# Modulated block: windowed attention, gated linear recurrence, output projection and gated FFN

A Trainium2 kernel in Tile, and a series of changes to it. Each change is traced through the code, then its result is given.

The kernel runs one modulated layer over 2176 tokens in phases that hand data on through DRAM scratch such as h2s, acts and x2s. In the projection and FFN products each fp32 operand is split into a high and a low F32R part, so such a product is three TensorE matmuls accumulated in PSUM, and ScalarE, VectorE and GpSimd make the splits and the elementwise work. Phase3a does the output projection and second norm one token tile per turn; phase4 forms gate and up products from seven half-size products per weight pair over three token chunks; phase5 does the down projection in two halves of 17 units. A call to store only queues a write, and the next step() issues it on nc.sync. Tiles of one tag share bufs slots, a slot comes free when every access to its earlier tile is done, and semaphores for tile dependencies are generated from the order in which the code makes the accesses.

## The inputs

The reference program's inputs, by name, type and shape:

~~~text
x_prompt: float32 [1, 128, 1024]
x_sample: float32 [1, 2048, 1024]
cache_k: float32 [1, 1, 128, 8, 64]
cache_v: float32 [1, 1, 128, 8, 64]
state_lru: float32 [1, 1, 2, 512]
c: float32 [1, 1024]
c_ctx: float32 [1024]
w_mod: float32 [1, 1024, 6144]
b_mod: float32 [1, 6144]
norm1: float32 [1, 1024]
norm2: float32 [1, 1024]
w_in: float32 [1, 1024, 2560]
w_out: float32 [1, 1024, 1024]
rpb: float32 [1, 8, 15, 31]
conv_w: float32 [1, 4, 512]
conv_b: float32 [1, 512]
lru_a: float32 [1, 2, 512]
lru_wr: float32 [1, 2, 8, 64, 64]
lru_br: float32 [1, 2, 512]
lru_wi: float32 [1, 2, 8, 64, 64]
lru_bi: float32 [1, 2, 512]
w_gate: float32 [1, 1024, 2816]
w_up: float32 [1, 1024, 2816]
w_down: float32 [1, 2816, 1024]
norm_final: float32 [1024]
~~~

## The kernel

This version passes the check below. Parts that the changes do not touch are left out, as marked.

~~~python
from contextlib import ExitStack
import concourse.bass as bass
import concourse.tile as tile
from concourse import mybir
F32 = mybir.dt.float32
F32R = mybir.dt.float32r
BF16 = mybir.dt.bfloat16
AF = mybir.ActivationFunctionType
OP = mybir.AluOpType
PSUM = bass.MemoryType.PSUM
DRAM = bass.MemoryType.DRAM
D = 1024
NTOK = 2176
NT = 17
KT = 8
NFF = 22
EPS = 1e-6
NEG = -1e30
P_C, P_N1, P_N2, P_CW, P_CB, P_LA, P_BR, P_BI, P_ST, NP = 0, 16, 24, 32, 48, 52, 60, 68, 76, 84
ROWS = [(0, 12, 4, 0), (4, 16, 0, 1), (12, 16, 0, 1), (20, 12, 0, 2)]
COLS = [(0, 24, 8, 0), (8, 32, 0, 1), (24, 32, 0, 1), (40, 24, 0, 2)]
UPCHUNKS = [list(range(6, 12)), list(range(12, 17)), list(range(0, 6))]
T_ROWS = [12, 16, 12]
T_COLS = [24, 32, 24]
def mask_offsets():
    off, o = {}, 0
    for rt in range(3):
        for ct in range(3):
            off[rt, ct] = o
            o += T_ROWS[rt] * T_COLS[ct]
    return off, o
MOFF, MW = mask_offsets()
def f32(ap):
    return ap.bitcast(F32)
def spans(tiles, i, j):
# ... lines 36 to 45 left out
class Body:
    def __init__(self, tc, A):
        self.tc, self.nc, self.A = tc, tc.nc, A
        self.late = []
    def pool(self, name, side=None, space=None):
        kw = dict(name=name, bufs=1, reuse_waits="tile")
        if side is not None:
            kw["side"] = side
        if space is not None:
            kw["space"] = space
            if space == DRAM:
                kw.pop("reuse_waits")
        return self.tc.alloc_tile_pool(**kw)
    def store(self, dst, src):
        self.late.append((dst, src))
    def step(self):
        for dst, src in self.late:
            self.nc.sync.dma_start(dst, src)
        self.late = []
    def b1(self):
        return self.ps.tile([128, 512], F32, name="b1", bufs=4)
    def b2(self):
        return self.ps.tile([128, 1024], F32, name="b2", bufs=2)
    def mm(self):
        return self.ps.tile([128, 512], F32, name="mm", bufs=4)
    def ax(self):
        return self.ps.tile([128, 512], F32, name="ax", bufs=4)
    def split(self, hi, lo, src, he, le):
        if he == "act":
            self.nc.scalar.activation(hi, src, AF.Copy)
        elif he == "dve":
            self.nc.vector.tensor_copy(hi, src)
        else:
            self.nc.gpsimd.tensor_scalar(hi, src, 1.0, 0.0, op0=OP.mult, op1=OP.add)
        e = self.nc.vector if le == "dve" else self.nc.gpsimd
        e.tensor_sub(lo, src, f32(hi))
    def weight(self, pool, src, tag, rawtag, bufs, he, le, rawbufs=2, width=1024):
        raw = pool.tile([128, width], F32, name=rawtag, bufs=rawbufs)
        self.nc.sync.dma_start(raw, src)
        hi = pool.tile([128, width], F32R, name=tag + "h", bufs=bufs)
        lo = pool.tile([128, width], F32R, name=tag + "l", bufs=bufs)
        self.split(hi, lo, raw, he, le)
        return hi, lo
    def rstd(self, pool, x, junk):
        nc = self.nc
        ss = pool.tile([128, 4], F32, name="ss", bufs=3)
        nc.scalar.activation(junk, x, AF.Square, accum_out=ss[:, 0:1])
        nc.gpsimd.tensor_scalar(ss[:, 1:2], ss[:, 0:1], 1.0 / D, EPS, op0=OP.mult, op1=OP.add)
        nc.gpsimd.tensor_tensor(ss[:, 2:3], ss[:, 1:2], self.mhalf, op=OP.pow)
        return ss[:, 2:3]
    def setup(self):
# ... lines 97 to 100 left out
        self.qh = dp.tile([4, 128, NTOK], F32R, name="qh_s")
        self.ql = dp.tile([4, 128, NTOK], F32R, name="ql_s")
        self.ks = dp.tile([8, 128, 2304], F32R, name="ks_s")
        self.vr = dp.tile([2048, 512], F32, name="vr_s")
        self.vs = dp.tile([4, 8, 128, 512], F32, name="vs_s")
        self.vctx = dp.tile([128, 512], F32, name="vctx_s")
        self.lrs = dp.tile([4, 128, 4, NTOK], F32, name="lrs_s")
        self.mix = dp.tile([8, 128, NTOK], F32, name="mix_s")
        self.x2s = dp.tile([NT, 128, D], F32, name="x2_s")
        self.acts = dp.tile([NFF, 128, NTOK], F32, name="act_s")
        self.gs = dp.tile([4, 1024], F32, name="g_s")
        self.h2s = dp.tile([8, 128, NTOK], F32, name="h2_s")
        self.tzs = dp.tile([8, 128, 512], F32, name="tz_s")
        self.prm = cp.tile([128, NP], F32, name="prm")
        nc.sync.dma_start(self.prm, A["prm"])
        self.ident = cp.tile([128, 128], F32, name="ident")
        nc.sync.dma_start(self.ident, A["ident"])
        self.mhalf = cp.tile([128, 1], F32, name="mhalf")
        nc.vector.memset(self.mhalf, -0.5)
        self.A1 = cp.tile([128, 8, 2], F32, name="A1")
        self.B1 = cp.tile([128, 8, 2], F32, name="B1")
        self.A2 = cp.tile([128, 8, 2], F32, name="A2")
        self.B2 = cp.tile([128, 8, 2], F32, name="B2")
        self.st = cp.tile([128, 8], F32, name="st")
        self.bstate = cp.tile([128, 4], F32, name="bstate")
        self.c8 = cp.tile([128, 8], F32, name="c8")
        self.nc8 = cp.tile([128, 8], F32, name="nc8")
        self.c16 = cp.tile([128, 8], F32, name="c16")
        self.carry = cp.tile([128, 4], F32, name="carry")
        self.sc = cp.tile([128, 8, 32], F32, name="sc")
    def silu_c(self):
        nc = self.nc
        nc.vector.memset(self.sc, 0.0)
        for r in range(2):
            nc.scalar.activation(self.sc[:, :, r], self.prm[:, P_C + 8 * r:P_C + 8 * r + 8], AF.Silu)
    def adaln_load(self, b, k, wp):
        t = []
        for h in range(2):
            wm = wp.tile([128, 1024], F32, name="wm", bufs=4)
            self.nc.sync.dma_start(wm, self.A["w_mod"][128 * k:128 * k + 128,
                                                       2048 * b + 1024 * h:2048 * b + 1024 * h + 1024])
            t.append(wm)
        return t
    def adaln_part(self, ps, wm, k, first, last):
        for g in range(4):
            self.nc.tensor.matmul(ps[32 * g:32 * g + 32, :], self.sc[:, k, :],
                                  wm[g // 2][:, 512 * (g % 2):512 * (g % 2) + 512], start=first, stop=last)
    def adaln_steps(self, b, wp, ep, M):
        bm = ep.tile([128, 640], F32, name="eg", bufs=3)[:, :512]
# ... lines 150 to 169 left out
    def columns(self, M):
        t = self.ax()
        for j in range(4):
            self.nc.tensor.transpose(t[:, 128 * j:128 * j + 128], M[:, 128 * j:128 * j + 128], self.ident)
        return t.rearrange("p (j g r) -> p j g r", j=4, g=4)
    def shift_cols(self, dst, t, g0):
        for g in range(2):
            self.nc.vector.tensor_copy(dst[:, 4 * g:4 * g + 4, :], t[:, :, g0 + g, 0:2])
    def scale_cols(self, dst, t, g0, norm):
        for g in range(2):
            n = self.prm[:, norm + 4 * g:norm + 4 * g + 4]
            self.nc.vector.scalar_tensor_tensor(dst[:, 4 * g:4 * g + 4, :], t[:, :, g0 + g, 0:2], 1.0,
                                                n[:, :, None].to_broadcast([128, 4, 2]),
                                                op0=OP.add, op1=OP.mult)
    def keep_row(self, i, M, g0, r):
        for h in range(2):
            row = 32 * (g0 + h) + r
            self.store(self.gs[i:i + 1, 512 * h:512 * h + 512], M[row:row + 1, :])
    def grow(self, dst, i):
        s = self.gs[i:i + 1, :]
        self.nc.sync.dma_start(dst, bass.AP(tensor=s.tensor, offset=s.offset, ap=[[0, 128], [1, D]]))
    def decay(self, wp):
        nc = self.nc
        a = self.prm[:, P_LA:P_LA + 8]
        e = wp.tile([128, 8], F32, name="dk_e")
        z = wp.tile([128, 8], F32, name="dk_z")
        z2 = wp.tile([128, 8], F32, name="dk_z2")
        s = wp.tile([128, 8], F32, name="dk_s")
# ... lines 198 to 216 left out
    def normed(self, xp, x, bufs):
        xh = xp.tile([128, D], F32, name="xh", bufs=bufs)
        rs = self.rstd(xp, x, xh)
        self.nc.vector.tensor_scalar(xh, x, rs, None, op0=OP.mult)
        return xh
    def transposed(self, xh, psum, evac):
        for i in range(2):
            t = psum()
            for k in range(4):
                self.nc.tensor.transpose(t[:, 128 * k:128 * k + 128],
                                         xh[:, 512 * i + 128 * k:512 * i + 128 * k + 128], self.ident)
            evac(4 * i, t.rearrange("p (k n) -> p k n", k=4))
    def modulate_steps(self, xh, dst, Am, Bm, r, psum):
        nc = self.nc
        parts = []
        self.transposed(xh, psum, lambda k, t: parts.append((k, t)))
        yield
        for k, t in parts:
            nc.vector.tensor_mul(dst[:, k:k + 4], t, Am[:, k:k + 4, r:r + 1].to_broadcast([128, 4, 128]))
        nc.gpsimd.tensor_add(dst, dst, Bm[:, :, r:r + 1].to_broadcast([128, KT, 128]))
    def phase1(self):
# ... lines 238 to 243 left out
        self.Mg = hp.tile([128, 512], F32, name="Mg")
# ... lines 245 to 247 left out
        R, W = {}, {}
        def raw_weights(i):
            if i < len(seq):
                R[i] = wp.tile([128, 1024], F32, name="wr", bufs=3)
                nc.sync.dma_start(R[i], A["win"][seq[i]])
        def weights(i):
            if i < len(seq):
                hi = wp.tile([128, 1024], F32R, name="wh", bufs=3)
                lo = wp.tile([128, 1024], F32R, name="wl", bufs=3)
                self.split(hi, lo, R.pop(i), "dve", "gp")
                W[i] = hi, lo
        def load_x(t):
            x = xp.tile([128, D], F32, name="x", bufs=2)
            nc.sync.dma_start(x, A["x"][128 * t:128 * t + 128, :])
            return x
        self.silu_c()
        hf = xp.tile([128, KT, 640], F32, name="hf")
        M0 = ep.tile([128, 640], F32, name="eg", bufs=3)[:, :512]
        bm = ep.tile([128, 640], F32, name="eg", bufs=3)[:, :512]
        ps = self.ax()
        xt, wm, xh = {}, {}, {}
        def turn0(t):
            x = xt.pop(t)
            rs = self.rstd(xp, x, xp.tile([128, D], F32, name="xh", bufs=1))
            nc.vector.tensor_scalar(x, x, rs, None, op0=OP.mult)
            self.transposed(x, self.mm, lambda i, z: nc.scalar.activation(
                hf[:, i:i + 4, 128 * t:128 * t + 128], z, AF.Copy))
        def load_w(k):
            wm[k] = self.adaln_load(0, k, xp)
# ... lines 277 to 301 left out
        self.gwh = lp.tile([128, 16, 128], F32R, name="gwh")
        self.gwl = lp.tile([128, 16, 128], F32R, name="gwl")
        graw = []
        for i in range(2):
            graw.append(xp.tile([128, 1024], F32, name="wm", bufs=4))
            nc.sync.dma_start(graw[i], A["gw"][i])
        def gate_weights(i):
            self.split(self.gwh[:, 8 * i:8 * i + 8].rearrange("p a b -> p (a b)"),
                       self.gwl[:, 8 * i:8 * i + 8].rearrange("p a b -> p (a b)"), graw[i], "act", "gp")
        def cached_keys():
            ck = ep.tile([128, 640], F32, name="eg", bufs=3)[:, :512]
            nc.sync.dma_start(ck, A["ckT"])
            ckh = ep.tile([128, 640], F32R, name="eh", bufs=2)[:, :512]
            ckl = ep.tile([128, 640], F32R, name="el", bufs=2)[:, :512]
            self.split(ckh, ckl, ck, "act", "dve")
            for p in range(4):
                self.store_k(p, ckh[:, 128 * p:128 * p + 128], ckl[:, 128 * p:128 * p + 128], 2048, 128)
        def split_chunk(c):
            n = 640 if c == 0 else 512
            hi, lo = [], []
            for k in range(KT):
                h = hp.tile([128, 640], F32R, name=f"hh{k}")
                l = hp.tile([128, 640], F32R, name=f"hl{k}")
# ... lines 325 to 338 left out
        for c in range(4):
# ... lines 340 to 356 left out
            if c < 3:
                xl, xs = [], []
                for j, t in enumerate(chunks[c + 1]):
# ... lines 360 to 362 left out
                    def turn(xs=xs, j=j, c=c):
                        if j == 0:
                            hfs[c + 1] = xp.tile([128, KT, 640], F32, name="hf")
                        hfn = hfs[c + 1]
                        g = self.modulate_steps(xs.pop(0), hfn[:, :, 128 * j:128 * j + 128], self.A1, self.B1, 0,
                                                self.ax)
                        next(g)
                        xs.append(g)
# ... lines 371 to 393 left out
            if c == 3:
                def early():
                    xp.release()
                    self.att_early()
                def early_b():
                    lp.release()
                    self.att_more()
# ... lines 401 to 430 left out
                    def pend(c=c, vps=vps, m=m):
                        if m == 3:
                            for j, t in enumerate(chunks[c]):
                                self.v_out(ep, t, vps[j])
# ... lines 435 to 463 left out
    def toeplitz(self, h, qrs):
        r = self.A["rpb"]
        for qr in qrs:
            src = bass.AP(tensor=r.tensor, offset=r.offset + h * 23 * 47 + (7 - qr) * 47,
                          ap=[[1, 16], [47, 16], [1, 32]])
            self.nc.sync.dma_start(self.tzs[h, 16 * qr:16 * qr + 16].rearrange("p (i j) -> p i j", j=32), src)
    def q_out(self, ep, c, m, ps, pcs):
        nc = self.nc
        qh = ep.tile([128, 640], F32R, name="eh", bufs=2)
        ql = ep.tile([128, 640], F32R, name="el", bufs=2)
        qf = ep.tile([128, 640], F32, name="eg", bufs=3)
# ... lines 475 to 490 left out
    def store_k(self, m, h, l, col, n):
        nc = self.nc
        d = f32(self.ks[2 * m:2 * m + 2].rearrange("h p c -> (h p) c"))
        s = slice(col, col + n)
        hs = d[0:64, s]
        self.store(bass.AP(tensor=hs.tensor, offset=hs.offset, ap=[[192 * 2304, 2], [2304, 64], [1, n]]),
                          f32(h))
        self.store(d[64:192, s], f32(l))
    def k_out(self, ep, c, m, ps, pcs):
        nc = self.nc
        kh = ep.tile([128, 640], F32R, name="eh", bufs=2)
        kl = ep.tile([128, 640], F32R, name="el", bufs=2)
# ... lines 503 to 505 left out
        if c == 0:
            kc = ep.tile([128, 128], F32, name="kc")
# ... lines 508 to 513 left out
    def v_out(self, ep, t, ps):
        nc = self.nc
        v = ep.tile([128, 640], F32, name="eg", bufs=3)[:, :512]
# ... lines 517 to 522 left out
    def v_window(self, G, w):
        c0, wc = COLS[w][:2]
        src = self.vr.rearrange("(r c) d -> r c d", c=64)[4 * G:4 * G + 4, c0:c0 + wc]
        self.nc.sync.dma_start(self.vs[w, G, 0:4 * wc].rearrange("(r c) d -> r c d", c=wc), src)
    def xb_out(self, lp, c, m, ps, pcs):
        nc = self.nc
        x = lp.tile([128, 648], F32, name=f"xb{m}")
# ... lines 530 to 543 left out
        if c < 3:
            h = lp.tile([128, 4], F32, name=f"halo{m}", bufs=2)
            nc.vector.tensor_copy(h, last)
            self.halo[m] = h
    def y_out(self, ep, c, m, ps, pcs, n):
        nc = self.nc
        g = ep.tile([128, 640], F32, name="eg", bufs=3)
        for p, (i, j) in zip(ps, pcs):
            nc.scalar.activation(g[:, i:j], p[:, :j - i], AF.Gelu_apprx_tanh)
        s0 = 0 if c == 0 else 128 + 512 * c
        self.store(self.lrs[m, :, 3, s0:s0 + n], g[:, :n])
    def lru(self, c, m):
# ... lines 556 to 563 left out
        xc = lp.tile([128, 640], F32, name="xc", bufs=2)
# ... lines 565 to 573 left out
        xh = lp.tile([128, 640], F32R, name="xch")
        xl = lp.tile([128, 640], F32R, name="xcl")
# ... lines 576 to 578 left out
        def products(d, g):
            wi = (m * 2 + d) * 2 + g
            ps[g] = []
            for i, j in pcs:
                p = self.ax()
                for n, (a, b) in enumerate(((self.gwh, xh), (self.gwh, xl), (self.gwl, xh))):
                    nc.tensor.matmul(p[:, :j - i], a[:, wi, :], b[:, i:j], start=(n == 0), stop=(n == 2))
                ps[g].append(p)
        def sigmoids(d, g):
            dst = lp.tile([128, 640], F32, name="rg" if g == 0 else "ig", bufs=2)
            (rt if g == 0 else it)[d] = dst
            col = (P_BR if g == 0 else P_BI) + 4 * d + m
            for p, (i, j) in zip(ps[g], pcs):
                nc.scalar.activation(dst[:, i:j], p[:, :j - i], AF.Sigmoid, bias=prm[:, col:col + 1])
        def inputs(d):
            nc.gpsimd.tensor_mul(it[d][:, :L], it[d][:, :L], xc[:, :L])
# ... lines 595 to 604 left out
        for d in range(2):
            col = 4 * d + m
            a = at[d] = lp.tile([128, 640], F32, name="ag", bufs=2)
            nc.scalar.activation(a[:, :L], rt[d][:, :L], AF.Exp, scale=self.c8[:, col:col + 1])
            s = lp.tile([128, 640], F32, name="sg", bufs=2)
# ... lines 610 to 620 left out
        h = lp.tile([128, 640], F32, name="sg", bufs=2)
# ... lines 622 to 635 left out
    def backward(self, bp):
# ... lines 637 to 639 left out
        T = {}
        def load(i):
            if i < len(seq):
                m, s0, n = seq[i]
                T[i] = bp.tile([128, 4, 512], F32, name="bk", bufs=3)
                nc.sync.dma_start(T[i][:, :, :n], self.lrs[m, :, :, s0:s0 + n])
# ... lines 646 to 664 left out
    def split_wo(self, pool, raw, k):
        h = pool.tile([128, D], F32R, name=f"woh{k}")
        l = pool.tile([128, D], F32R, name=f"wol{k}")
        self.split(h, l, raw, "act", "dve")
        self.wo[k] = (h, l)
    def att_early(self):
# ... lines 671 to 673 left out
        self.msk = tp.tile([128, MW], BF16, name="msk")
        nc.sync.dma_start(self.msk, A["msk"])
        self.vc = tp.tile([128, 512], F32, name="vc")
        nc.sync.dma_start(self.vc, A["cv"])
        self.vx = tp.tile([128, 512], F32, name="vx")
        nc.sync.dma_start(self.vx, self.vctx)
    def att_more(self):
        self.te = self.pool("attb", side="right")
        self.load_bias(0)
        self.load_rows(0, 0)
    def load_bias(self, p):
        for h in range(2):
            T = self.TZ[p, h] = self.te.tile([128, 16, 32], F32, name="tz", bufs=4)
            self.nc.sync.dma_start(T.rearrange("p i j -> p (i j)"), self.tzs[2 * p + h])
    def load_keys(self, p):
        for h in range(2):
            k = self.K[p, h] = self.ta.tile([128, 2304], F32R, name=f"k{h}", bufs=2)
            self.nc.sync.dma_start(f32(k), f32(self.ks[2 * p + h]))
    def load_rows(self, p, rb):
# ... lines 693 to 695 left out
        for h in range(2):
            q = self.Q[p, rb, h] = tp.tile([128, 512], F32R, name=f"q{h}", bufs=3)
# ... lines 698 to 700 left out
        q = self.Q2[p, rb] = tp.tile([128, 512], F32R, name="q2", bufs=3)
        nc.sync.dma_start(f32(q[:, :nq]), f32(self.ql[p, :, c0:c0 + nq]))
        if not ctx:
            row0, nr = ROWS[rb][:2]
            for G in range(row0 // 4, (row0 + nr) // 4):
                if (p, G) not in self.V:
                    v = self.V[p, G] = tp.tile([128, 4, 128], F32, name="vg", bufs=9)
# ... lines 708 to 710 left out
    def phase2(self):
# ... lines 712 to 719 left out
        bts = [tp.tile([128, 640], F32, name=f"bt{i}") for i in range(4)]
# ... lines 721 to 745 left out
        def geom(blk):
            p, rb, cb = blk
            if rb == 4:
                return 512, 0, 128
            nr, wc = ROWS[rb][1], COLS[cb][1]
            return 512 - nr * wc, nr // 4, 4 * wc
        P, SM, PT, T2 = {}, {}, {}, {}
        def scores(u):
# ... lines 754 to 761 left out
            S = self.b2()
# ... lines 763 to 771 left out
            P[u] = tp.tile([128, 640], F32, name="pt", bufs=5)
            SM[u] = tp.tile([128, 4], F32, name="sm", bufs=6)
# ... lines 774 to 776 left out
        def probs(u):
            off = geom(u[0])[0]
            x, sm = P[u][:, off:640], SM[u]
            nc.scalar.activation(x, x, AF.Exp, bias=sm[:, 0:1], scale=-1.0, accum_out=sm[:, 1:2])
            nc.vector.reciprocal(sm[:, 2:3], sm[:, 1:2])
            nc.gpsimd.tensor_scalar(x, x, sm[:, 2:3], 0.0, op0=OP.mult, op1=OP.add)
        def probs_T(u):
# ... lines 784 to 786 left out
            T = PT[u] = tp.tile([128, 640], F32, name="pT", bufs=4)
# ... lines 788 to 801 left out
        def values(blk):
            p, rb, cb = blk
            off, ng, w4 = geom(blk)
            O = self.b1()
            T = [PT.pop((blk, h)) for h in range(2)]
# ... lines 807 to 815 left out
            if (p, rb) not in MO:
                MO[p, rb] = tp.tile([128, 512], F32, name="mo", bufs=3)
# ... lines 818 to 826 left out
        def rest():
            yield from self.backward(bp)
            nc.sync.dma_start(A["st"], self.st)
            yield
            ks, raw = (4, 5, 6, 7, 0), {}
            for i in range(len(ks) + 1):
                if i < len(ks):
                    raw[i] = bp.tile([128, 4, 512], F32, name="bk", bufs=3)[:, 0:2].rearrange("p a b -> p (a b)")
                    nc.sync.dma_start(raw[i], A["w_out"][128 * ks[i]:128 * ks[i] + 128, :])
                if i:
                    self.split_wo(self.wop, raw.pop(i - 1), ks[i - 1])
                yield
        rest = rest()
        units = [(b, h) for b in blocks for h in range(2)]
        nu = len(units)
        LA = 3
        done, opened = None, False
        for i in range(nu + LA + 1):
            self.step()
            for j in ((0, 1, 2) if i == 0 else (i + 2,)):
                if j < nu:
                    bias(*units[j])
            if i < nu:
                (p, rb, cb), h = units[i]
                if h == 0 and cb == 0:
                    if rb == 0:
                        self.load_rows(p, 1)
                        self.load_rows(p, 2)
                    elif rb == 1 and p < 3:
                        self.load_bias(p + 1)
                        self.load_keys(p + 1)
                    elif rb == 2:
                        self.load_rows(p, 3)
                    elif rb == 3:
                        self.load_rows(p, 4)
                        if p < 3:
                            self.load_rows(p + 1, 0)
                scores(units[i])
            if 1 <= i <= nu:
                probs(units[i - 1])
            if i >= LA and i - LA < nu:
                probs_T(units[i - LA])
            if done is not None:
                values(done)
                done = None
            if i >= LA and i - LA < nu and units[i - LA][1] == 1:
                done = units[i - LA][0]
            if i % 4 == 2 and not opened:
                try:
                    next(rest)
                except StopIteration:
                    bp.release()
                    self.opened()
                    opened = True
        if done is not None:
            values(done)
        self.step()
# ... lines 884 to 887 left out
    def opened(self):
        self.oe = self.pool("ope")
        self.M, self.raw = {}, {}
    def load_mix(self, t):
        raw = self.raw[t] = self.oe.tile([128, KT, 128], F32, name="mr")
        self.nc.sync.dma_start(raw, self.mix[:, :, 128 * t:128 * t + 128].rearrange("k p n -> p k n"))
    def split_mix(self, t):
        mh = self.oe.tile([128, KT, 128], F32R, name="mh", bufs=2)
        ml = self.oe.tile([128, KT, 128], F32R, name="ml", bufs=2)
        self.split(mh, ml, self.raw.pop(t), "act", "dve")
        self.M[t] = mh, ml
    def phase3a(self):
        nc, A = self.nc, self.A
        self.ps = self.pool("psum3", space=PSUM)
        tiles = list(range(1, NT)) + [0]
        M, X = self.M, {}
        self.load_mix(tiles[0])
        self.hp = self.pool("hpa", side="right")
        self.sg = self.pool("stg", side="right")
        op = self.pool("op", side="right")
        raw = {k: op.tile([128, D], F32, name="x", bufs=3) for k in (1, 2, 3)}
        for k in (1, 2, 3):
            nc.sync.dma_start(raw[k], A["w_out"][128 * k:128 * k + 128, :])
        self.split_mix(tiles[0])
        self.load_mix(tiles[1])
        for k in (1, 2, 3):
            self.split_wo(op, raw[k], k)
        g1 = [op.tile([128, D], F32, name=f"g1{r}") for r in range(2)]
        for r in range(2):
            self.grow(g1[r], r)
        def load_x(t):
            X[t] = op.tile([128, D], F32, name="x", bufs=3)
            nc.sync.dma_start(X[t], A["x"][128 * t:128 * t + 128, :])
        def product(t):
# ... lines 922 to 924 left out
            for i, k in enumerate((4, 5, 6, 7, 0, 1, 2, 3)):
                wh, wl = self.wo[k]
                for j in range(2):
                    s = slice(512 * j, 512 * j + 512)
                    nc.tensor.matmul(ps[j], mh[:, k], wh[:, s], start=(i == 0), stop=False)
                    nc.tensor.matmul(ps[j], mh[:, k], wl[:, s], start=False, stop=False)
                for j in range(2):
                    s = slice(512 * j, 512 * j + 512)
                    nc.tensor.matmul(ps[j], ml[:, k], wh[:, s], start=False, stop=(i == KT - 1))
            x2 = op.tile([128, D], F32, name="x2", bufs=2)
            for j in range(2):
                s = slice(512 * j, 512 * j + 512)
                nc.vector.tensor_mul(x2[:, s], ps[j], g1[r][:, s])
            nc.gpsimd.tensor_add(x2, x2, X.pop(t))
            self.store(self.x2s[t], x2)
            return self.normed(op, x2, 2)
        def norm(t, xh):
            r = 1 if t == 0 else 0
            h2 = op.tile([128, KT, 128], F32, name="h2", bufs=2)
            for _ in self.modulate_steps(xh, h2, self.A2, self.B2, r, self.b1):
                pass
            self.store(self.h2s[:, :, 128 * t:128 * t + 128].rearrange("k p n -> p k n"), h2)
        load_x(tiles[0])
        prev = None
        for i, t in enumerate(tiles):
            self.step()
            if i + 1 < NT:
                load_x(tiles[i + 1])
                self.split_mix(tiles[i + 1])
            if i + 2 < NT:
                self.load_mix(tiles[i + 2])
            xh = product(t)
            if prev is not None:
                norm(*prev)
            prev = t, xh
            if i == 14:
                self.early_ffn()
# ... lines 962 to 967 left out
    def stage_tokens(self, tiles):
        half = 64 * len(tiles)
        c0 = 128 * tiles[0]
        x = {}
        for i in range(2):
            for j in range(2):
                t = self.sg.tile([128, 4, 384], F32, name=f"st{i}{j}")
                src = self.h2s[4 * i:4 * i + 4, :, c0 + half * j:c0 + half * j + half]
                self.nc.sync.dma_start(t[:, :, :half], src.rearrange("k p n -> p k n"))
                x[i, j] = t[:, :, :half]
        return half, x
    def early_sums(self, st):
        half, x = st
        t = self.sg.tile([128, 4, 384], F32, name="stt")[:, :, :half]
        self.nc.gpsimd.tensor_sub(t, x[0, 1], x[0, 0])
        x["T1"] = t
        self.nc.gpsimd.tensor_sub(x[0, 1], x[1, 1], x[0, 1])
    def token_operand(self, st, op, pool):
        nc = self.nc
        half, x = st
        src = {0: (0, 0), 1: "T1", 2: (0, 0), 3: (1, 1), 4: (0, 1), 5: (1, 0), 6: (1, 0)}[op]
        if op == 2:
            nc.vector.tensor_sub(x[0, 0], x[1, 1], x["T1"])
        if op == 6:
            nc.gpsimd.tensor_sub(x[1, 0], x[1, 0], x[0, 0])
        hi = pool.tile([128, 4, 384], F32R, name=f"b{op}h")
        lo = pool.tile([128, 4, 384], F32R, name=f"b{op}l")
        self.split(hi[:, :, :half], lo[:, :, :half], x[src], "act", "dve")
        self.B[op] = hi, lo
    def early_ffn(self):
        self.B = {}
        self.first = self.stage_tokens(UPCHUNKS[0])
        self.wraw = {}
        for n in range(2):
            self.load_pair(n)
        self.early_sums(self.first)
        for op in range(2):
            self.token_operand(self.first, op, self.hp)
    def load_pair(self, n):
        if n >= 66:
            return
        p, w = n % 22 // 2, ("wg", "wu")[n % 2]
        self.wraw[n] = []
        for i in range(2):
            t = self.hp.tile([128, D], F32, name="wr", bufs=4)
            self.nc.sync.dma_start(t, self.A[w][2 * p + i])
            self.wraw[n].append(t)
    def phase4(self):
        nc = self.nc
        self.ps = self.pool("psum4", space=PSUM)
        fp = self.pool("ffn")
        for op in range(2, 7):
            self.token_operand(self.first, op, fp)
        W, SM = {}, {}
        nj = 66 * 7
        LA = 7
        def sums(j):
            if j >= nj:
                return
            n, pos = divmod(j, 7)
            if pos not in (1, 2, 3, 4):
                return
            r1, r2 = self.wraw[n]
            a11, a12, a21, a22 = r1[:, :512], r1[:, 512:], r2[:, :512], r2[:, 512:]
            t = SM[j] = fp.tile([128, 512], F32, name="su", bufs=4)
            if pos == 1:
                nc.vector.tensor_add(t, a21, a22)
            elif pos == 2:
                nc.vector.tensor_sub(t, SM[j - 1], a11)
            elif pos == 3:
                nc.vector.tensor_sub(t, a12, SM[j - 1])
            else:
                nc.vector.tensor_sub(t, a11, a21)
        def make(j):
            if j >= nj:
                return
            n, pos = divmod(j, 7)
            r1, r2 = self.wraw[n]
            src = {0: r1[:, :512], 5: r1[:, 512:], 6: r2[:, 512:]}.get(pos)
            hi = fp.tile([128, 512], F32R, name="wh", bufs=9)
            lo = fp.tile([128, 512], F32R, name="wl", bufs=9)
            self.split(hi, lo, SM[j] if src is None else src, "act", "dve" if pos in (0, 5) else "gp")
            W[j] = hi, lo
            if pos == 6:
                self.wraw.pop(n)
                self.load_pair(n + 2)
        for j in range(LA):
            sums(j)
            make(j)
        sums(LA)
        for c, tiles in enumerate(UPCHUNKS):
            half = 64 * len(tiles)
            c0 = 128 * tiles[0]
            G = {}
            nxt = None
            for q in range(22):
                n = 22 * c + q
                up = q % 2
                if q == 4 and c < 2:
                    nxt = self.stage_tokens(UPCHUNKS[c + 1])
                if q == 8 and c < 2:
                    self.early_sums(nxt)
                if c == 2 and q == 2:
                    self.sg.release()
                    self.down_early()
                P = {}
                O = [fp.tile([128, 768], F32, name="ua" if up else "gt", bufs=2) for _ in range(2)]
                for pos in range(7):
                    self.step()
                    j = 7 * n + pos
                    sums(j + LA + 1)
                    make(j + LA)
                    ps = P[pos] = self.ps.tile([128, 512], F32, name="pp", bufs=8)[:, :half]
                    ah, al = W.pop(j)
                    bh, bl = self.B[pos]
                    for k in range(4):
                        s = slice(128 * k, 128 * k + 128)
                        nc.tensor.matmul(ps, ah[:, s], bh[:, k, :half], start=(k == 0), stop=False)
                        nc.tensor.matmul(ps, ah[:, s], bl[:, k, :half], start=False, stop=False)
                        nc.tensor.matmul(ps, al[:, s], bh[:, k, :half], start=False, stop=(k == 3))
                    if nxt is not None and q == 21:
                        self.token_operand(nxt, pos, self.hp if pos < 2 else fp)
                    lo, hi = slice(0, half), slice(half, 2 * half)
                    if pos == 0:
                        s1 = fp.tile([128, 384], F32, name="s1", bufs=2)[:, :half]
                        nc.scalar.activation(s1, ps, AF.Copy)
                    elif pos == 2:
                        u = fp.tile([128, 384], F32, name="u", bufs=2)[:, :half]
                        nc.vector.tensor_add(u, ps, s1)
                        nc.vector.tensor_add(O[0][:, hi], P[1], u)
                    elif pos == 3:
                        nc.vector.tensor_add(O[0][:, hi], ps, O[0][:, hi])
                    elif pos == 4:
                        nc.vector.tensor_add(u, ps, u)
                        nc.vector.tensor_add(O[1][:, hi], P[1], u)
                        self.gated(up, G, O, 1, half, 2 * half)
                    elif pos == 5:
                        nc.vector.tensor_add(O[0][:, lo], ps, s1)
                        self.gated(up, G, O, 0, 0, 2 * half)
                        if up:
                            self.store(self.acts[q - 1, :, c0:c0 + 2 * half], O[0][:, :2 * half])
                    elif pos == 6:
                        nc.vector.tensor_add(O[1][:, lo], ps, u)
                        self.gated(up, G, O, 1, 0, half)
                        if up:
                            self.store(self.acts[q, :, c0:c0 + 2 * half], O[1][:, :2 * half])
                if not up:
                    G = O
        self.step()
        fp.release()
        self.ps.release()
    def gated(self, up, G, O, i, a, b):
        if up:
            self.nc.gpsimd.tensor_mul(O[i][:, a:b], O[i][:, a:b], G[i][:, a:b])
        else:
            self.nc.scalar.activation(O[i][:, a:b], O[i][:, a:b], AF.Silu)
    def make_down(self, pool, n, le):
        hi = pool.tile([128, D], F32R, name="wdh", bufs=self.nwd[pool])
        lo = pool.tile([128, D], F32R, name="wdl", bufs=self.nwd[pool])
        self.split(hi, lo, self.wraw.pop(("d", n)), "act", le)
        self.WD[n] = hi, lo
    def load_down(self, n):
        if n < NFF:
            t = self.wraw["d", n] = self.hp.tile([128, D], F32, name="wr", bufs=4)
            self.nc.sync.dma_start(t, self.A["wd"][128 * n:128 * n + 128, :])
    def down_early(self):
        self.ep = self.pool("wde", side="right")
        self.WD, self.nwd = {}, {self.ep: 3}
    def phase5(self):
        nc, A = self.nc, self.A
        self.ps = self.pool("psum5", space=PSUM)
        fp = self.pool("down")
        self.nwd[fp] = 10
        hp = self.hp
        def pool_of(n):
            return self.ep if n in (0, 1, 2, 13, 14, 15) else fp
        RA, X2, H = {}, {}, {}
        units = [(r, t) for r in range(2) for t in range(NT)]
        pairs = [(r, t) for r in range(2) for t in range(0, NT, 2)]
        def load_act(i):
            if i < len(pairs):
                r, t = pairs[i]
                n = 128 if t == NT - 1 else 256
                a = RA[r, t // 2] = fp.tile([128, 11, 256], F32, name="ar", bufs=2)
                nc.sync.dma_start(a[:, :, :n],
                                  self.acts[11 * r:11 * r + 11, :, 128 * t:128 * t + n].rearrange("f p n -> p f n"))
        def load_x2(u):
            if u < len(units):
                r, t = units[u]
                X2[u] = fp.tile([128, D], F32, name="x2", bufs=2)
                nc.sync.dma_start(X2[u], self.x2s[t])
        def split_act(u):
            if u < len(units):
                r, t = units[u]
                raw = RA[r, t // 2][:, :, 128 * (t % 2):128 * (t % 2) + 128]
                hi = hp.tile([128, 4, 384], F32R, name=f"b{u % 2}h").rearrange("p a b -> p (a b)")[:, :1408]
                lo = hp.tile([128, 4, 384], F32R, name=f"b{u % 2}l").rearrange("p a b -> p (a b)")[:, :1408]
                hi, lo = (z.rearrange("p (f n) -> p f n", f=11) for z in (hi, lo))
                self.split(hi, lo, raw, "act", "dve")
                H[u] = hi, lo
                if t % 2 or t == NT - 1:
                    load_act(pairs.index((r, t - t % 2)) + 2)
        for n in range(4):
            self.load_down(n)
        load_act(0)
        g2 = [fp.tile([128, D], F32, name=f"g2{r}") for r in range(2)]
        for n in range(3):
            self.make_down(self.ep, n, "gp")
            self.load_down(n + 4)
        split_act(0)
        load_x2(0)
        nf = fp.tile([128, D], F32, name="nf")
        nfa = A["nf"]
        for n in range(3, 13):
            self.make_down(fp, n, "gp" if n % 3 else "dve")
            self.load_down(n + 4)
            if n == 6:
                self.grow(g2[0], 2)
                self.grow(g2[1], 3)
            if n == 8:
                nc.sync.dma_start(nf, bass.AP(tensor=nfa.tensor, offset=nfa.offset, ap=[[0, 128], [1, D]]))
                load_act(1)
        for u, (r, t) in enumerate(units):
            self.step()
            split_act(u + 1)
            load_x2(u + 1)
            ps = self.b2()
            ah, al = H.pop(u)
            for i in range(11):
                wh, wl = self.WD[11 * r + i]
                for j in range(2):
                    s = slice(512 * j, 512 * j + 512)
                    nc.tensor.matmul(ps[:, s], ah[:, i], wh[:, s], start=(i == 0), stop=False)
                    nc.tensor.matmul(ps[:, s], ah[:, i], wl[:, s], start=False, stop=False)
                for j in range(2):
                    s = slice(512 * j, 512 * j + 512)
                    nc.tensor.matmul(ps[:, s], al[:, i], wh[:, s], start=False, stop=(i == 10))
                if r == 0 and t == NT - 1 and i < 9:
                    n = 13 + i
                    self.make_down(pool_of(n), n, "gp" if n % 2 else "dve")
                    self.load_down(n + 4)
            tmp = fp.tile([128, D], F32, name="tm", bufs=2)
            x2 = X2.pop(u)
            nc.vector.tensor_mul(tmp, ps, g2[1 if t == 0 else 0])
            nc.gpsimd.tensor_add(x2, x2, tmp)
            if r == 0:
                self.store(self.x2s[t], x2)
            else:
                rs = self.rstd(fp, x2, tmp)
                nc.vector.scalar_tensor_tensor(tmp, x2, rs, nf, op0=OP.mult, op1=OP.mult)
                self.store(A["y"][128 * t:128 * t + 128, :], tmp)
        self.step()
        fp.release()
        self.ep.release()
        self.hp.release()
        self.ps.release()
    def run(self, upto=9):
# ... lines 1225 to 1228 left out
        if upto >= 3:
            self.phase3a()
        elif upto >= 2:
            self.oe.release()
            self.wop.release()
        if upto == 3:
            self.sg.release()
            self.hp.release()
        if upto >= 4:
            self.phase4()
        if upto == 4:
            self.ep.release()
            self.hp.release()
        if upto >= 5:
            self.phase5()
        self.cp.release()
        self.dp.release()
def masks():
# ... lines 1247 to 1250 left out
    for rb, rt in ((0, 0), (1, 1), (3, 2)):
        row0, nr, _, _ = ROWS[rb]
        for cb, ct in ((0, 0), (1, 1), (3, 2)):
# ... lines 1254 to 1256 left out
            kr, kc = row0 + np.arange(nr), col0 + np.arange(wc)
            ok = ((kr[None] >= rs[:, None]) & (kr[None] < rs[:, None] + 8))[:, :, None] & \
                 ((kc[None] >= cs[:, None]) & (kc[None] < cs[:, None] + 16))[:, None, :]
            out[:, MOFF[rt, ct]:MOFF[rt, ct] + nr * wc] = np.where(ok, 0.0, NEG).reshape(128, -1)
    return out.astype(ml_dtypes.bfloat16)
def arrange(inp):
    import numpy as np
    def cols(a):
        a = np.asarray(a)
        return np.moveaxis(a.reshape(a.shape[:-1] + (-1, 128)), -1, 0).reshape(128, -1)
    def blocks(w):
        return np.stack([w[:, i:i + 128].reshape(8, 128, 128).transpose(1, 0, 2).reshape(128, 1024)
                         for i in range(0, w.shape[1], 128)])
# ... lines 1270 to 1297 left out
    o["cv"] = a["cache_v"][0, 0].reshape(128, 512)
    o["nf"] = a["norm_final"].reshape(1, 1024)
    o["msk"] = masks()
    o["ident"] = np.eye(128, dtype=np.float32)
    return {k: np.ascontiguousarray(v) for k, v in o.items()}
OUTS = {"y": (NTOK, D), "kT": (512, 128), "v": (128, 512), "st": (128, 8)}
def build(arrays, upto=9):
    import concourse.bacc as bacc
    nc = bacc.Bacc("TRN2", target_bir_lowering=False, num_devices=1)
    A = {k: nc.dram_tensor(f"in_{k}", v.shape, F32 if v.dtype.itemsize == 4 else BF16, kind="ExternalInput").ap() for k, v in arrays.items()}
    for k, s in OUTS.items():
        A[k] = nc.dram_tensor(f"out_{k}", s, F32, kind="ExternalOutput").ap()
# ... lines 1310 to 1324 left out
~~~

## The check

Each version is built for the chip and then run in the instruction-level simulator with its race detector on. The run must end, and the outputs must be finite and agree with the reference within bounds. A version can fail by a data race (a PSUM bank conflict among them), a semaphore race, a deadlock, NaN or inf, wrong values, a read of memory that it has not written, or a refusal by the build. The simulator fills memory that was never written with NaN and refuses most reads of bytes that still belong to an earlier tile. Tile gives a tile its slot at its first write; tiles of one tag take their slots in the order in which the code first writes them, while other ready work may be reordered; a deadlock over slots is found when the kernel is built.

## Change 1, to the kernel above

~~~diff
--- before.py
+++ after.py
@@ -957,8 +957,14 @@
             if prev is not None:
                 norm(*prev)
             prev = t, xh
+            if i == 9:
+                early = self.early_ffn()
+            if i >= 9:
+                next(early, None)
             if i == 14:
-                self.early_ffn()
+                self.early_sums(self.first)
+            elif i > 14:
+                self.token_operand(self.first, i - 15, self.hp)
         norm(*prev)
         self.step()
         op.release()
@@ -968,41 +974,41 @@
     def stage_tokens(self, tiles):
         half = 64 * len(tiles)
         c0 = 128 * tiles[0]
-        x = {}
-        for i in range(2):
-            for j in range(2):
-                t = self.sg.tile([128, 4, 384], F32, name=f"st{i}{j}")
-                src = self.h2s[4 * i:4 * i + 4, :, c0 + half * j:c0 + half * j + half]
-                self.nc.sync.dma_start(t[:, :, :half], src.rearrange("k p n -> p k n"))
-                x[i, j] = t[:, :, :half]
-        return half, x
+        st = half, {}
+        for i, j in ((0, 0), (0, 1), (1, 1), (1, 0)):
+            t = self.sg.tile([128, 4, 384], F32, name=f"st{i}{j}")
+            src = self.h2s[4 * i:4 * i + 4, :, c0 + half * j:c0 + half * j + half]
+            self.nc.sync.dma_start(t[:, :, :half], src.rearrange("k p n -> p k n"))
+            st[1][i, j] = t[:, :, :half]
+            yield st
     def early_sums(self, st):
         half, x = st
         t = self.sg.tile([128, 4, 384], F32, name="stt")[:, :, :half]
         self.nc.gpsimd.tensor_sub(t, x[0, 1], x[0, 0])
         x["T1"] = t
         self.nc.gpsimd.tensor_sub(x[0, 1], x[1, 1], x[0, 1])
+    def token_sum(self, st, op):
+        half, x = st
+        if op == 1:
+            self.nc.vector.tensor_sub(x[0, 0], x[1, 1], x["T1"])
+        elif op == 3:
+            self.nc.gpsimd.tensor_sub(x[0, 0], x[1, 0], x[0, 0])
     def token_operand(self, st, op, pool):
-        nc = self.nc
         half, x = st
-        src = {0: (0, 0), 1: "T1", 2: (0, 0), 3: (1, 1), 4: (0, 1), 5: (1, 0), 6: (1, 0)}[op]
-        if op == 2:
-            nc.vector.tensor_sub(x[0, 0], x[1, 1], x["T1"])
-        if op == 6:
-            nc.gpsimd.tensor_sub(x[1, 0], x[1, 0], x[0, 0])
+        src = ((0, 0), "T1", (0, 0), (1, 1), (0, 1), (1, 0), (0, 0))[op]
         hi = pool.tile([128, 4, 384], F32R, name=f"b{op}h")
         lo = pool.tile([128, 4, 384], F32R, name=f"b{op}l")
-        self.split(hi[:, :, :half], lo[:, :, :half], x[src], "act", "dve")
+        self.split(hi[:, :, :half], lo[:, :, :half], x[src], "act", "gp" if op in (1, 5) else "dve")
         self.B[op] = hi, lo
     def early_ffn(self):
-        self.B = {}
-        self.first = self.stage_tokens(UPCHUNKS[0])
-        self.wraw = {}
+        self.B, self.wraw = {}, {}
+        g = self.stage_tokens(UPCHUNKS[0])
+        for n in range(4):
+            self.first = next(g)
+            yield
         for n in range(2):
             self.load_pair(n)
-        self.early_sums(self.first)
-        for op in range(2):
-            self.token_operand(self.first, op, self.hp)
+            yield
     def load_pair(self, n):
         if n >= 66:
             return
@@ -1016,8 +1022,6 @@
         nc = self.nc
         self.ps = self.pool("psum4", space=PSUM)
         fp = self.pool("ffn")
-        for op in range(2, 7):
-            self.token_operand(self.first, op, fp)
         W, SM = {}, {}
         nj = 66 * 7
         LA = 7
@@ -1051,10 +1055,13 @@
             if pos == 6:
                 self.wraw.pop(n)
                 self.load_pair(n + 2)
+        sums(1)
         for j in range(LA):
-            sums(j)
+            sums(j + 2)
             make(j)
-        sums(LA)
+            if 0 < j < 6:
+                self.token_sum(self.first, j)
+                self.token_operand(self.first, j + 1, fp)
         for c, tiles in enumerate(UPCHUNKS):
             half = 64 * len(tiles)
             c0 = 128 * tiles[0]
@@ -1064,7 +1071,8 @@
                 n = 22 * c + q
                 up = q % 2
                 if q == 4 and c < 2:
-                    nxt = self.stage_tokens(UPCHUNKS[c + 1])
+                    for nxt in self.stage_tokens(UPCHUNKS[c + 1]):
+                        pass
                 if q == 8 and c < 2:
                     self.early_sums(nxt)
                 if c == 2 and q == 2:
@@ -1075,7 +1083,7 @@
                 for pos in range(7):
                     self.step()
                     j = 7 * n + pos
-                    sums(j + LA + 1)
+                    sums(j + LA + 2)
                     make(j + LA)
                     ps = P[pos] = self.ps.tile([128, 512], F32, name="pp", bufs=8)[:, :half]
                     ah, al = W.pop(j)
@@ -1086,6 +1094,7 @@
                         nc.tensor.matmul(ps, ah[:, s], bl[:, k, :half], start=False, stop=False)
                         nc.tensor.matmul(ps, al[:, s], bh[:, k, :half], start=False, stop=(k == 3))
                     if nxt is not None and q == 21:
+                        self.token_sum(nxt, pos)
                         self.token_operand(nxt, pos, self.hp if pos < 2 else fp)
                     lo, hi = slice(0, half), slice(half, 2 * half)
                     if pos == 0:
~~~

The change spreads the first FFN chunk's staging over phase3a turns 9 to 16, moves the operand differences into token_sum, and runs sums one step further ahead. Two things are to be checked: whether every h2s column that a stage_tokens load reads has been stored before that load is issued, and whether each in-place rewrite of x[0, 0] follows the last use of its old value.

`tiles` is 1 to 16, then 0. In turn i, `norm(*prev)` queues tile i's `h2` through `self.store`, and `self.step()` issues that store at the top of turn i + 1. At the end of turn i, stores have been issued for tiles up to i - 1. `UPCHUNKS[0]` is tiles 6 to 11 with `half` 384, so half 0 is tiles 6 to 8 and half 1 is tiles 9 to 11.

`early` advances once a turn from turn 9. The (0, 0) load at turn 9 finds tiles 6 to 8 stored. The (0, 1) load is issued at turn 10: tile 9 is stored, tile 10 still sits in `self.late`, and tile 11 is not yet normalised. The load precedes those stores in the code, so nothing makes it wait, and 256 of its 384 columns were never written. The (1, 1) load at turn 11 lacks tile 11 too, but comes later.

`x[0, 0]` is in order: `early_sums` and operand 0 read it before `token_sum` 1, operand 2 before `token_sum` 3. The (0, 1) load reads NaN in those 256 columns.

Verdict: it produces NaN or inf.

Result: the version produced NaN or inf.

~~~text
NonfiniteError: h2_s_73 has 131072 nan elements, 66.66666666666666%
~~~

## Change 2, to the kernel above

~~~diff
--- before.py
+++ after.py
@@ -957,8 +957,14 @@
             if prev is not None:
                 norm(*prev)
             prev = t, xh
+            if i == 9:
+                early = self.early_ffn()
+            if i >= 9:
+                next(early, None)
             if i == 14:
-                self.early_ffn()
+                self.early_sums(self.first)
+            elif i > 14:
+                self.token_operand(self.first, i - 15, self.hp)
         norm(*prev)
         self.step()
         op.release()
@@ -968,43 +974,49 @@
     def stage_tokens(self, tiles):
         half = 64 * len(tiles)
         c0 = 128 * tiles[0]
-        x = {}
-        for i in range(2):
-            for j in range(2):
-                t = self.sg.tile([128, 4, 384], F32, name=f"st{i}{j}")
-                src = self.h2s[4 * i:4 * i + 4, :, c0 + half * j:c0 + half * j + half]
-                self.nc.sync.dma_start(t[:, :, :half], src.rearrange("k p n -> p k n"))
-                x[i, j] = t[:, :, :half]
-        return half, x
+        st = half, {}
+        for i, j in ((0, 0), (1, 0), (0, 1), (1, 1)):
+            t = self.sg.tile([128, 4, 384], F32, name=f"st{i}{j}")
+            src = self.h2s[4 * i:4 * i + 4, :, c0 + half * j:c0 + half * j + half]
+            self.nc.sync.dma_start(t[:, :, :half], src.rearrange("k p n -> p k n"))
+            st[1][i, j] = t[:, :, :half]
+            yield st
     def early_sums(self, st):
         half, x = st
         t = self.sg.tile([128, 4, 384], F32, name="stt")[:, :, :half]
         self.nc.gpsimd.tensor_sub(t, x[0, 1], x[0, 0])
         x["T1"] = t
         self.nc.gpsimd.tensor_sub(x[0, 1], x[1, 1], x[0, 1])
+    def token_sum(self, st, op):
+        half, x = st
+        if op == 1:
+            self.nc.vector.tensor_sub(x[0, 0], x[1, 1], x["T1"])
+        elif op == 3:
+            self.nc.gpsimd.tensor_sub(x[0, 0], x[1, 0], x[0, 0])
     def token_operand(self, st, op, pool):
-        nc = self.nc
         half, x = st
-        src = {0: (0, 0), 1: "T1", 2: (0, 0), 3: (1, 1), 4: (0, 1), 5: (1, 0), 6: (1, 0)}[op]
-        if op == 2:
-            nc.vector.tensor_sub(x[0, 0], x[1, 1], x["T1"])
-        if op == 6:
-            nc.gpsimd.tensor_sub(x[1, 0], x[1, 0], x[0, 0])
+        src = ((0, 0), "T1", (0, 0), (1, 1), (0, 1), (1, 0), (0, 0))[op]
         hi = pool.tile([128, 4, 384], F32R, name=f"b{op}h")
         lo = pool.tile([128, 4, 384], F32R, name=f"b{op}l")
-        self.split(hi[:, :, :half], lo[:, :, :half], x[src], "act", "dve")
+        self.split(hi[:, :, :half], lo[:, :, :half], x[src], "act", "gp" if op in (1, 5) else "dve")
         self.B[op] = hi, lo
     def early_ffn(self):
-        self.B = {}
-        self.first = self.stage_tokens(UPCHUNKS[0])
-        self.wraw = {}
+        self.B, self.wraw = {}, {}
+        g = self.stage_tokens(UPCHUNKS[0])
         for n in range(2):
-            self.load_pair(n)
-        self.early_sums(self.first)
-        for op in range(2):
-            self.token_operand(self.first, op, self.hp)
+            self.first = next(g)
+            yield
+        self.load_pair(0)
+        yield
+        for n in range(2):
+            self.first = next(g)
+            yield
+        self.load_pair(1)
+        yield
     def load_pair(self, n):
         if n >= 66:
+            for i in range(2):
+                self.load_down(2 * n - 132 + i)
             return
         p, w = n % 22 // 2, ("wg", "wu")[n % 2]
         self.wraw[n] = []
@@ -1016,8 +1028,6 @@
         nc = self.nc
         self.ps = self.pool("psum4", space=PSUM)
         fp = self.pool("ffn")
-        for op in range(2, 7):
-            self.token_operand(self.first, op, fp)
         W, SM = {}, {}
         nj = 66 * 7
         LA = 7
@@ -1051,10 +1061,13 @@
             if pos == 6:
                 self.wraw.pop(n)
                 self.load_pair(n + 2)
+        sums(1)
         for j in range(LA):
-            sums(j)
+            sums(j + 2)
             make(j)
-        sums(LA)
+            if 0 < j < 6:
+                self.token_sum(self.first, j)
+                self.token_operand(self.first, j + 1, fp)
         for c, tiles in enumerate(UPCHUNKS):
             half = 64 * len(tiles)
             c0 = 128 * tiles[0]
@@ -1064,7 +1077,8 @@
                 n = 22 * c + q
                 up = q % 2
                 if q == 4 and c < 2:
-                    nxt = self.stage_tokens(UPCHUNKS[c + 1])
+                    for nxt in self.stage_tokens(UPCHUNKS[c + 1]):
+                        pass
                 if q == 8 and c < 2:
                     self.early_sums(nxt)
                 if c == 2 and q == 2:
@@ -1075,7 +1089,7 @@
                 for pos in range(7):
                     self.step()
                     j = 7 * n + pos
-                    sums(j + LA + 1)
+                    sums(j + LA + 2)
                     make(j + LA)
                     ps = P[pos] = self.ps.tile([128, 512], F32, name="pp", bufs=8)[:, :half]
                     ah, al = W.pop(j)
@@ -1085,7 +1099,10 @@
                         nc.tensor.matmul(ps, ah[:, s], bh[:, k, :half], start=(k == 0), stop=False)
                         nc.tensor.matmul(ps, ah[:, s], bl[:, k, :half], start=False, stop=False)
                         nc.tensor.matmul(ps, al[:, s], bh[:, k, :half], start=False, stop=(k == 3))
+                    if c == 2 and q == 21:
+                        self.down_first(pos)
                     if nxt is not None and q == 21:
+                        self.token_sum(nxt, pos)
                         self.token_operand(nxt, pos, self.hp if pos < 2 else fp)
                     lo, hi = slice(0, half), slice(half, 2 * half)
                     if pos == 0:
@@ -1133,6 +1150,26 @@
     def down_early(self):
         self.ep = self.pool("wde", side="right")
         self.WD, self.nwd = {}, {self.ep: 3}
+        self.RA = {0: self.ep.tile([128, 11, 128], F32, name="ar0")}
+    def load_act(self, pool, u, r, t, n):
+        if u:
+            self.RA[u] = pool.tile([128, 11, 256], F32, name="ar", bufs=2)
+        self.nc.sync.dma_start(self.RA[u][:, :, :n],
+                               self.acts[11 * r:11 * r + 11, :, 128 * t:128 * t + n].rearrange("f p n -> p f n"))
+    def split_act(self, u, raw):
+        hi, lo = (self.hp.tile([128, 4, 384], F32R, name=f"b{u % 2}{z}").rearrange("p a b -> p (a b)")[:, :1408]
+                  .rearrange("p (f n) -> p f n", f=11) for z in "hl")
+        self.split(hi, lo, raw, "act", "dve")
+        self.H[u] = hi, lo
+    def down_first(self, pos):
+        if pos == 0:
+            self.load_act(None, 0, 0, 0, 128)
+            self.H = {}
+        elif pos == 2:
+            self.split_act(0, self.RA[0])
+        elif pos > 2 and pos < 6:
+            self.make_down(self.ep, pos - 3, "dve")
+            self.load_down(pos + 1)
     def phase5(self):
         nc, A = self.nc, self.A
         self.ps = self.pool("psum5", space=PSUM)
~~~

The change spreads the first chunk's staging over phase3a turns, interleaved with load_pair, and prepares the first down-projection operands at the end of phase4, while phase5 keeps its own loads. Two things are to be checked: whether the wr, wdh and b0h slots filled by down_first come free for phase5's own tiles, and whether h2s holds tiles 9 to 11 before the (0, 1) and (1, 1) loads.

`load_pair(66)` and `load_pair(67)` put down weights 0 to 3 in the four `wr` slots. `down_first` splits 0 to 2 and loads 4 to 6, leaving 3 to 6 resident. The `acts` rows 0 to 10 that `ar0` takes were stored by the end of `q == 11`. Phase5 begins with its own `load_down(0)` to `load_down(3)` and later reloads 4 to 6, so the resident tiles have no reader and are released after their DMAs. The early `wdh` and `wdl` tiles are touched only inside their own split, because phase5 replaces `self.WD[n]` before any matmul; all three slots return. `b0h` has one slot: operand 0's last matmuls are at pos 0 of `q == 21`, `split_act` writes at pos 2, and phase5's local `split_act(0)` follows that split's own reads.

In phase3a, tile i is normalised in turn i and stored by the `step()` of turn i + 1, so turn i ends with tiles up to i - 1 stored. The generator issues (0, 0) at turn 9, (1, 0) at 10, `load_pair(0)` at 11, (0, 1) at 12 and (1, 1) at 13. Half 0 needs tile 8 and half 1 tile 11; both are stored in time, and `early_sums` comes at turn 14.

Verdict: it passes the check.

Result: the version passed the check.

## Change 3, on top of change 2

~~~diff
--- before.py
+++ after.py
@@ -1003,20 +1003,14 @@
     def early_ffn(self):
         self.B, self.wraw = {}, {}
         g = self.stage_tokens(UPCHUNKS[0])
-        for n in range(2):
+        for n in range(4):
             self.first = next(g)
             yield
-        self.load_pair(0)
-        yield
         for n in range(2):
-            self.first = next(g)
+            self.load_pair(n)
             yield
-        self.load_pair(1)
-        yield
     def load_pair(self, n):
         if n >= 66:
-            for i in range(2):
-                self.load_down(2 * n - 132 + i)
             return
         p, w = n % 22 // 2, ("wg", "wu")[n % 2]
         self.wraw[n] = []
@@ -1099,8 +1093,6 @@
                         nc.tensor.matmul(ps, ah[:, s], bh[:, k, :half], start=(k == 0), stop=False)
                         nc.tensor.matmul(ps, ah[:, s], bl[:, k, :half], start=False, stop=False)
                         nc.tensor.matmul(ps, al[:, s], bh[:, k, :half], start=False, stop=(k == 3))
-                    if c == 2 and q == 21:
-                        self.down_first(pos)
                     if nxt is not None and q == 21:
                         self.token_sum(nxt, pos)
                         self.token_operand(nxt, pos, self.hp if pos < 2 else fp)
@@ -1150,26 +1142,6 @@
     def down_early(self):
         self.ep = self.pool("wde", side="right")
         self.WD, self.nwd = {}, {self.ep: 3}
-        self.RA = {0: self.ep.tile([128, 11, 128], F32, name="ar0")}
-    def load_act(self, pool, u, r, t, n):
-        if u:
-            self.RA[u] = pool.tile([128, 11, 256], F32, name="ar", bufs=2)
-        self.nc.sync.dma_start(self.RA[u][:, :, :n],
-                               self.acts[11 * r:11 * r + 11, :, 128 * t:128 * t + n].rearrange("f p n -> p f n"))
-    def split_act(self, u, raw):
-        hi, lo = (self.hp.tile([128, 4, 384], F32R, name=f"b{u % 2}{z}").rearrange("p a b -> p (a b)")[:, :1408]
-                  .rearrange("p (f n) -> p f n", f=11) for z in "hl")
-        self.split(hi, lo, raw, "act", "dve")
-        self.H[u] = hi, lo
-    def down_first(self, pos):
-        if pos == 0:
-            self.load_act(None, 0, 0, 0, 128)
-            self.H = {}
-        elif pos == 2:
-            self.split_act(0, self.RA[0])
-        elif pos > 2 and pos < 6:
-            self.make_down(self.ep, pos - 3, "dve")
-            self.load_down(pos + 1)
     def phase5(self):
         nc, A = self.nc, self.A
         self.ps = self.pool("psum5", space=PSUM)
~~~

The change issues the four stage_tokens loads on consecutive phase3a turns with both load_pair calls after them, and removes the early down-projection work from phase4. Two things are to be checked: whether each staged h2s half has been flushed by step before the turn that loads it, and whether phase5 by itself loads and splits every weight and activation tile that its matmuls read.

`norm(*prev)` in turn i handles tile i and only queues its `h2`; the `self.step()` that opens turn i + 1 issues the store. A load at the end of turn i therefore finds tiles up to i - 1. `early_ffn` now makes its four `next(g)` calls on turns 9, 10, 11 and 12, in the order (0, 0), (1, 0), (0, 1), (1, 1). With `half` 384, half 0 is tiles 6 to 8 and half 1 tiles 9 to 11.

The first two loads need tile 8, stored at the top of turn 9. The (0, 1) load is issued at turn 11. Tiles 9 and 10 are stored, but tile 11 was normalised in that same turn and waits in `self.late` until turn 12. The load stands before that store in the code, so no dependency holds it, and its last 128 of 384 columns were never written. The (1, 1) load at turn 12 finds all three tiles.

Phase5 stands alone: it calls `load_down(0)` to `load_down(3)`, splits weights 0 to 12 before the units and 13 to 21 in unit 16, and uses its local `load_act` and `split_act`. The staged NaN arises before it.

Verdict: it produces NaN or inf.

Result: the version produced NaN or inf.

~~~text
NonfiniteError: h2_s_73 has 65536 nan elements, 33.33333333333333%
~~~

## Change 4, on top of change 2

~~~diff
--- before.py
+++ after.py
@@ -1089,7 +1089,7 @@
                 for pos in range(7):
                     self.step()
                     j = 7 * n + pos
-                    sums(j + LA + 2)
+                    sums(j + LA + 1)
                     make(j + LA)
                     ps = P[pos] = self.ps.tile([128, 512], F32, name="pp", bufs=8)[:, :half]
                     ah, al = W.pop(j)
@@ -1175,19 +1175,16 @@
         self.ps = self.pool("psum5", space=PSUM)
         fp = self.pool("down")
         self.nwd[fp] = 10
-        hp = self.hp
-        def pool_of(n):
-            return self.ep if n in (0, 1, 2, 13, 14, 15) else fp
-        RA, X2, H = {}, {}, {}
+        RA, X2, H = self.RA, {}, self.H
         units = [(r, t) for r in range(2) for t in range(NT)]
-        pairs = [(r, t) for r in range(2) for t in range(0, NT, 2)]
-        def load_act(i):
-            if i < len(pairs):
-                r, t = pairs[i]
-                n = 128 if t == NT - 1 else 256
-                a = RA[r, t // 2] = fp.tile([128, 11, 256], F32, name="ar", bufs=2)
-                nc.sync.dma_start(a[:, :, :n],
-                                  self.acts[11 * r:11 * r + 11, :, 128 * t:128 * t + n].rearrange("f p n -> p f n"))
+        loads = [(1, 128)] + [(u, 128 if units[u][1] == NT - 1 else 256)
+                              for u in range(2, 2 * NT) if units[u][1] % 2 == 0]
+        nload = [0]
+        def load_act():
+            if nload[0] < len(loads):
+                u, n = loads[nload[0]]
+                nload[0] += 1
+                self.load_act(fp, u, *units[u], n)
         def load_x2(u):
             if u < len(units):
                 r, t = units[u]
@@ -1195,38 +1192,30 @@
                 nc.sync.dma_start(X2[u], self.x2s[t])
         def split_act(u):
             if u < len(units):
-                r, t = units[u]
-                raw = RA[r, t // 2][:, :, 128 * (t % 2):128 * (t % 2) + 128]
-                hi = hp.tile([128, 4, 384], F32R, name=f"b{u % 2}h").rearrange("p a b -> p (a b)")[:, :1408]
-                lo = hp.tile([128, 4, 384], F32R, name=f"b{u % 2}l").rearrange("p a b -> p (a b)")[:, :1408]
-                hi, lo = (z.rearrange("p (f n) -> p f n", f=11) for z in (hi, lo))
-                self.split(hi, lo, raw, "act", "dve")
-                H[u] = hi, lo
-                if t % 2 or t == NT - 1:
-                    load_act(pairs.index((r, t - t % 2)) + 2)
-        for n in range(4):
-            self.load_down(n)
-        load_act(0)
+                first = u if u in RA else u - 1
+                self.split_act(u, RA[first][:, :, 128 * (u - first):128 * (u - first) + 128])
+                if first < u or (first, 128) in loads:
+                    load_act()
+        def pool_of(n):
+            return self.ep if n in (0, 1, 2, 13, 14, 15) else fp
         g2 = [fp.tile([128, D], F32, name=f"g2{r}") for r in range(2)]
-        for n in range(3):
-            self.make_down(self.ep, n, "gp")
-            self.load_down(n + 4)
-        split_act(0)
-        load_x2(0)
         nf = fp.tile([128, D], F32, name="nf")
         nfa = A["nf"]
+        load_act()
         for n in range(3, 13):
-            self.make_down(fp, n, "gp" if n % 3 else "dve")
+            self.make_down(fp, n, "gp" if n % 2 else "dve")
             self.load_down(n + 4)
-            if n == 6:
-                self.grow(g2[0], 2)
-                self.grow(g2[1], 3)
-            if n == 8:
-                nc.sync.dma_start(nf, bass.AP(tensor=nfa.tensor, offset=nfa.offset, ap=[[0, 128], [1, D]]))
-                load_act(1)
+            if n == 10:
+                split_act(1)
+        load_x2(0)
+        self.grow(g2[0], 2)
+        self.grow(g2[1], 3)
+        load_act()
+        nc.sync.dma_start(nf, bass.AP(tensor=nfa.tensor, offset=nfa.offset, ap=[[0, 128], [1, D]]))
         for u, (r, t) in enumerate(units):
             self.step()
-            split_act(u + 1)
+            if u:
+                split_act(u + 1)
             load_x2(u + 1)
             ps = self.b2()
             ah, al = H.pop(u)
~~~

The change makes phase5 use the weights and activations prepared by down_first, reloads ar on a new schedule, and shortens the main-loop sums lookahead by one step. Two things are to be checked: whether every SM entry is right when make reads it and the su slots turn over between lead-in and main loop, and whether each RA tile is loaded and stays intact until its last split_act.

The lead-in calls `sums(1)` and `sums(j + 2)` for j 0 to 6, which covers 1 to 8. The main loop starts with `sums(8)` again: pair 1, pos 1, the same `a21 + a22` from `wraw[1]`, which is popped only at j = 6. `sums(9)` and `make(8)` read the second copy; the first has no reader and is released after its write. The `su` tiles come in the order 1, 2, 3, 4, 8, 8, 9, 10, 11, 15, and each can take the slot four back. The second 8 takes entry 2's, after `sums(3)` and `make(2)`; 11 takes the dead copy's; 15, at j = 7, follows `make(8)` at j = 1.

`RA[0]` lives in `ar0`, loaded and split in `down_first`; the `acts` rows it reads, 0 to 10, were stored by the end of `q == 11`. `RA[1]` is read once, by `split_act(1)` at `n == 10`, which loads `RA[2]`; the later `load_act()` puts `RA[4]` in `RA[1]`'s slot. `if u:` skips a second read. From then on a load follows the last split of the tile whose slot it takes: `split_act(3)` loads `RA[6]`, `split_act(15)` loads `RA[17]`, `split_act(16)` loads `RA[19]`. Two slots suffice.

Verdict: it passes the check.

Result: the version passed the check.

## Change 5, on top of change 4

~~~diff
--- before.py
+++ after.py
@@ -1089,7 +1089,7 @@
                 for pos in range(7):
                     self.step()
                     j = 7 * n + pos
-                    sums(j + LA + 1)
+                    sums(j + LA + 2)
                     make(j + LA)
                     ps = P[pos] = self.ps.tile([128, 512], F32, name="pp", bufs=8)[:, :half]
                     ah, al = W.pop(j)
@@ -1168,7 +1168,7 @@
         elif pos == 2:
             self.split_act(0, self.RA[0])
         elif pos > 2 and pos < 6:
-            self.make_down(self.ep, pos - 3, "dve")
+            self.make_down(self.ep, pos - 3, "gp")
             self.load_down(pos + 1)
     def phase5(self):
         nc, A = self.nc, self.A
~~~

The change restores the longer sums lookahead in phase4 and moves the low-part subtraction of the first three down-projection weights from the vector engine to gpsimd. Two things are to be checked: whether sums writes each SM entry once, with its su slot free and its wraw pair present, and whether the wr slots reused by load_down in down_first wait for make_down's gpsimd reads.

The lead-in's `sums(1)` and `sums(j + 2)` cover 1 to 8, and `sums(j + LA + 2)` starts at 9, so each `SM` entry is written once. Its furthest reach is at pos 6 of pair n, where it forms pos 1 of pair n + 2. `wraw[n + 2]` was loaded when `make` finished pair n, seven steps earlier; the pop at pos 6 of pair n itself is of pair n + 1. A pair writes four sums into four `su` slots, so this one can take the slot of pair n + 1's pos 1, whose readers, the pos 2 sum and its `make`, ran at pos 0 and pos 1 of pair n. At n = 64 the index is 463, past `nj` = 462, and `sums` returns.

At `q == 21` the `wr` slots hold down weights 0 to 3. At pos 3, `make_down` copies weight 0 on ScalarE and `gpsimd.tensor_sub` reads the raw tile. `load_down(4)` follows in the code and takes that slot only when all accesses, the gpsimd read included, are done. Pos 4 and 5 repeat this for 1 and 2. Unit 0's matmuls depend on the gpsimd-written `wdl` tiles, so they wait too.

Verdict: it passes the check.

Result: the version passed the check.
